# A change to a kernel

A Trainium2 kernel in raw Bass. Each change is traced through the code before it is run; then its result is given, and at the end why.

## The inputs

From the reference program:

~~~python
D_MODEL = 1024
BATCH = 1
SEQ = 512
DEPTH = 1
GRID_W = 64
CTX_LEN = 256
EPS = 1e-6
NA_HEADS = 8
HEAD_DIM = 64
NA_WIDTH = NA_HEADS * HEAD_DIM
NA_ROWS = 8
NA_COLS = 16
ROPE_THETA = 10000.0
SSD_HEADS = 8
SSD_HEAD_DIM = 64
SSD_WIDTH = SSD_HEADS * SSD_HEAD_DIM
SSD_GROUPS = 2
SSD_STATE = 128
SSD_CONV = 3
SSD_CHUNK = 128
GN = SSD_GROUPS * SSD_STATE
XBC_WIDTH = SSD_WIDTH + 2 * GN
MIX_WIDTH = NA_WIDTH + SSD_WIDTH
IN_WIDTH = 3 * NA_WIDTH + SSD_WIDTH + XBC_WIDTH + 2 * SSD_HEADS
D_FF = 2816
FFN_CONV = 3
N_MIXERS = 2
ATT_Q_HEADS = 16
ATT_KV_HEADS = 4
ATT_GROUP = ATT_Q_HEADS // ATT_KV_HEADS
ATT_HEAD_DIM = 64
WINDOW = 128
ATT_BLOCK = 128
REL_BUCKETS = 32
REL_MAX_DIST = 128
RET_HEADS = 4
RET_QK_DIM = D_MODEL // RET_HEADS
RET_V_DIM = 2 * RET_QK_DIM
RET_CHUNK = 128
ROPE_BASE = 10000.0
FFN_HIDDEN = -(-8 * D_MODEL // (3 * 256)) * 256
_drawn_inputs = setup_inputs
def setup_inputs(seed=0):
    out = dict(first_inputs(seed))
    for name, value in second_inputs(seed + 1).items():
        if name != "x":
            out[name + "_2"] = value
    return out
def setup_inputs(seed=0):
    import zlib
    import numpy as np
    out = dict(_drawn_inputs(seed))
    spreads = {}
    factors = {'ctx': 17.372,
     'rpb': 7.085,
     'ssd_conv_b': 8.0,
     'ssd_d': 8.0,
     'ffn_conv_b': 8.0,
     'att_sink_2': 8.0,
     'mix_norm_pre_2': 4.493,
     'mix_norm_post_2': 3.291,
     'ffn_norm_pre_2': 3.019,
     'ffn_norm_post_2': 4.415,
     'c_ctx': 5.075}
    for name, (base, spread) in spreads.items():
        noise = np.random.default_rng([zlib.crc32(name.encode()), seed]).standard_normal(out[name].shape)
        drawn = base * np.exp(spread * noise) if base else spread * noise
        out[name] = __import__('jax').numpy.asarray(drawn.astype(out[name].dtype))
    for name, factor in factors.items():
        out[name] = (out[name] * factor).astype(out[name].dtype)
    return out
~~~

## The kernel

This version passes the check below. Parts that the changes do not touch are left out, as marked.

~~~python
from contextlib import ExitStack
import concourse.bass as bass
import numpy as np
from concourse import mybir
ALU = mybir.AluOpType
ACT = mybir.ActivationFunctionType
F32 = mybir.dt.float32
F32R = mybir.dt.float32r
AX_X = mybir.AxisListType.X
P = 128
D = 1024
DC = D // P
S = 512
CTX = 256
ROWS = 8
EPS = 1e-6
# ... lines 17 to 26 left out
B_QKV, B_O, B_UP2, B_DOWN2, B_END = 49, 55, 59, 81, 92
KINDS = [("k", j) for j in range(4)] + [("v", j) for j in range(4)] + [("xs", j) for j in range(4)] \
    + [("b", 0), ("b", 1), ("c", 0), ("c", 1)] + [("z", j) for j in range(3)] + [("q", j) for j in range(4)] + [("z", 3)]
COLS = {"q": 0, "k": 512, "v": 1024, "z": 1536, "xs": 2048, "b": 2560, "c": 2816}
N_CTX = 14
DT_COL = 3072
KEY_COL = [0, 8, 24, 32]
VARIANT = [0, 1, 1, 2]
VAR_AT = [16, 8, 0]
WT = 48
PCOL, _at = {}, 0
for _n, _w in [("norm1", 8), ("norm2", 8), ("final", 8), ("mixpre", 8), ("mixpost", 8), ("ffnpre", 8),
               ("ffnpost", 8), ("ssdnorm", 4), ("conv", 32), ("d", 4), ("fconv", 4 * FC), ("adab", 48),
               ("adab2", 48), ("cvec", 16), ("c2", 8), ("sink", 16), ("dtb", 16), ("alog", 16), ("relb", 16)]:
    PCOL[_n] = (_at, _w)
# ... lines 42 to 48 stand in the diff
ARENA = 28672
A_HCTX, A_ACC1, A_VT, A_VCT, A_XSCT, A_BCT = 0, 2048, 6144, 8192, 9216, 10240
A_KT, A_KCT, A_X, A_XST, A_BT, A_CT, A_COS, A_SIN, A_TMP = 10752, 12800, 13824, 17920, 19968, 20992, 22016, 22528, 23040
A_QT, A_ZT, A_CON2, A_HCH = 13824, 25088, 17920, 13824
A_VCTX, A_VKEY, A_DTRAW, A_XTOK, A_BTOK, A_ROW1 = 0, 2048, 1024, 6144, 27136, 27136
A_PROB, A_PT = [9216, 9728, 10240, 1024], [23552, 22016]
A_HIN, A_XW, A_STATE, A_XDT, A_CS, A_CB, A_E = 2048, [23040, 24576], 1024, 0, 10240, 14336, 22016
A_XR, A_HID, A_ROW2, A_T, A_SQ = 0, 4096, 15360, 21504, 23552
A2_PT, A2_BIAS, A2_Q, A2_K, A2_PROB = 2048, 5120, 8192, 16384, 20480
A_PROW, A_TURN, A_XN, A_JUNK, A_XRT = 0, 2048, 16384, 20480, 24576
A_OVER = 8192
A_ASIDE = {57: 0, 58: 4096, 90: 8192, 91: 12288}
class Chain:
    def __init__(self, eng, sem):
        self.eng, self.sem, self.n, self.turn = eng, sem, 0, 0
# ... lines 64 to 72 left out
def build(nc, T):
    es = ExitStack()
    with es:
        def sb(name, shape, dt=F32):
            return es.enter_context(nc.sbuf_tensor(name, shape, dt))
        def sem(name):
            return es.enter_context(nc.semaphore(name))
        ps = [es.enter_context(nc.psum_tensor(f"bank{i}", [P, 512], F32)) for i in range(8)]
        w_raw = [sb(f"w_raw{s}", [P, BLK]) for s in range(2)]
        w_hi = [sb(f"w_hi{s}", [P, BLK], F32R) for s in range(2)]
        w_lo = [sb(f"w_lo{s}", [P, BLK], F32R) for s in range(2)]
        h_hi = sb("h_hi", [P, DC, S], F32R)
        h_lo = sb("h_lo", [P, DC, S], F32R)
        ada = sb("ada_ring", [P, 2 * BLK])
        par = sb("params", [P, NPAR])
        con = sb("constants", [P, NCON])
        wdt = sb("w_dt", [P, DC * 16])
# ... lines 90 to 96 stand in the diff
        over = sb("arena_rounded", [P, 16384], F32R)
        sb("arena_end", [P, ARENA - A_OVER - 16384])
        def view(tensor, at, *dims):
            v = tensor[:, at:at + int(np.prod(dims))]
            if len(dims) == 2:
                return v.rearrange("p (a b) -> p a b", b=dims[1])
            if len(dims) == 3:
                return v.rearrange("p (a b c) -> p a b c", b=dims[1], c=dims[2])
            return v
        def view4(tensor, at, a, b, c):
            return tensor[:, at:at + a * b * c].rearrange("p (a b c) -> p a b c", b=b, c=c)
        def A(at, *dims):
            return view(arena, at, *dims)
        def par_(name, rows=P):
            return par[0:rows, PCOL[name][0]:PCOL[name][0] + PCOL[name][1]]
        def con_(name):
            return con[:, CCOL[name][0]:CCOL[name][0] + CCOL[name][1]]
# ... lines 114 to 119 stand in the diff
        mod2 = view(small, 104, 48)
        silu_c2, gain3, gain4 = view(small, 152, DC), view(small, 160, DC), view(small, 168, DC)
        post1, post2 = view(small, 176, DC), view(small, 184, DC)
        neg_max, row_sum, row_inv, sink_e = (view(small, 192 + 16 * k, 16) for k in range(4))
        neg_a = small[:, 368:384]
        neg_sink, sink_in, ctx_top = view(small, 256, 16), view(small, 272, 16), view(small, 288, 16)
        dtok = view(small, 520, 6, 32)
        cscol = view(small, 712, 2, 48)
        tmp48 = view(small, 808, 2, 48)
        wend = view(small, 904, 2, 48)
        par_in, con_in, x_in, ctx_in, wdt_in, x_again, cs_in, con2_in = map(sem, (
            "par_in", "con_in", "x_in", "ctx_in", "wdt_in", "x_again", "cs_in", "con2_in"))
        raw_in = [sem(f"raw_in{s}") for s in range(2)]
        ada_in = [sem(f"ada_in{s}") for s in range(2)]
# ... lines 134 to 138 left out
        ctx_done, ctx_free = sem("ctx_done"), sem("ctx_free")
# ... lines 140 to 146 left out
        dt_done, dt_act, dt_dve = sem("dt_done"), sem("dt_act"), sem("dt_dve")
# ... lines 148 to 162 left out
                                              "ptr", "pt_act", "pt_dve", "pv", "ohi", "olo")}
        sd = {n: sem(f"ssd_{n}") for n in ("tr", "tok", "cs", "col", "wend", "xw", "st", "stf", "cb", "cbf", "bc",
                                           "diff", "dmin", "dexp", "e", "bcf", "m", "y", "yf", "yz", "sq", "mean", "root", "yn", "hi", "lo")}
        brow_dram = nc.dram_tensor("bias_rows", (16, 512), F32, kind="Internal").ap()
        copies_dram = nc.dram_tensor("bias_copies", (16, P, 512), F32, kind="Internal").ap()
        block = es.enter_context(nc.Block())
        row_slot = [ada[:, 0:BLK], ada[:, BLK:], A(A_ACC1, BLK), A(A_ACC1 + BLK, BLK)]
        X, XR, HC = A(A_X, DC, S), A(A_XR, DC, S), A(A_HCTX, DC, CTX)
        row1, row2 = A(A_ROW1, 1024), A(A_ROW2, 1024)
        HID = A(A_HID, FC, S)
        q1, kT, kcT, vcT = view4(arena, A_QT, 4, 2, S), A(A_KT, 4, S), A(A_KCT, 4, CTX), A(A_VCT, 4, CTX)
        xsT, xscT, bT, bcT, cT, zT = (A(A_XST, 4, S), A(A_XSCT, 4, CTX), A(A_BT, 2, S), A(A_BCT, 2, CTX),
                                      A(A_CT, 2, S), A(A_ZT, 4, S))
        vkey, vctx, xtok, btok = A(A_VKEY, 8, 512), A(A_VCTX, 2, 512), A(A_XTOK, 6, 512), A(A_BTOK, 6, 256)
# ... lines 177 to 183 stand in the diff
        aside = {b: (over[:, at:at + BLK], over[:, at + BLK:at + 2 * BLK]) for b, at in A_ASIDE.items()}
        def high_aside(act, b):
            act.wait_ge(raw_in[b % 2], 16 * (b // 2 + 1))
            nc.scalar.activation(aside[b][0], w_raw[b % 2][:], ACT.Copy).then_inc(hi_done, 1)
        def low_aside(pool, b):
            pool.wait_ge(hi_done, b + 1)
            for q in range(4):
                part = slice(q * 512, q * 512 + 512)
                last = nc.gpsimd.tensor_tensor(aside[b][1][:, part], w_raw[b % 2][:, part], aside[b][0][:, part], ALU.subtract)
            last.then_inc(lo_done, 1)
        def load_ada(eng, src, c, off=0):
            eng.wait_ge(ada_used, c - 1 + off)
            s = c % 2
            eng.dma_start(ada[:, s * BLK:(s + 1) * BLK], src).then_inc(ada_in[s], 16)
# ... lines 198 to 202 left out
        def high(act, b, off=0, used=None):
# ... lines 204 to 206 left out
            nc.scalar.activation(w_hi[b % 2][:], w_raw[b % 2][:], ACT.Copy).then_inc(hi_done, 1)
        def low(pool, b, off=0, used=None):
# ... lines 209 to 211 left out
            for q in range(4):
                part = slice(q * 512, q * 512 + 512)
                last = nc.gpsimd.tensor_tensor(w_lo[b % 2][:, part], w_raw[b % 2][:, part], w_hi[b % 2][:, part], ALU.subtract)
            last.then_inc(lo_done, 1)
        def chunk_products(b, ft, bank, k, first=0, final=DC - 1):
            hi, lo = (w[b % 2][:, :].rearrange("p (f k n) -> p f k n", f=2, k=DC) for w in (w_hi, w_lo))
            for m, (w, x) in enumerate(((hi, h_hi), (hi, h_lo), (lo, h_hi))):
# ... lines 219 to 241 left out
        def down_products(pe, b, off, gslot, bank_free=None):
            pe.wait_ge(lo_done, b + 1 + off)
            hi, lo = (w[b % 2][:, :].rearrange("p (k f n) -> p k f n", k=2, f=DC) for w in (w_hi, w_lo))
            def product(k, f):
                for m, (w, x) in enumerate(((hi, h_hi), (hi, h_lo), (lo, h_hi))):
# ... lines 247 to 263 left out
        def row_product(w, slot, k, t, h, start, stop):
            part, cols = slice(t * P, t * P + P), slice(512 * h, 512 * h + 512)
            for m, (x, n) in enumerate(((h_hi, 0), (h_lo, 0), (h_hi, 1))):
# ... lines 267 to 286 left out
        def squares(act, r, c, src, buf, n=S, scale=1.0):
# ... lines 288 to 291 left out
        def add_squares(dve, r, c, buf, n=S):
# ... lines 293 to 303 left out
        def mean(pe, r, buf, bank, n=S):
            pe.wait_ge(sq_used, 8 * r + 8)
            s = buf[:, 2, 0:n] if r != 1 else tmp[:, 3, 0:n]
            for t in range(n // P):
                last = nc.tensor.matmul(ps[bank][:, t:t + 1], s[:, t * P:(t + 1) * P], con_("mean")[:, 0:1], start=True, stop=True)
            last.then_inc(mean_done, 1)
        def mean_head(pe, r, buf, bank):
            pe.wait_ge(sq_used, 8 * r + 7)
            for t in range(4):
                nc.tensor.matmul(ps[bank][:, t:t + 1], buf[:, 2, t * P:(t + 1) * P], con_("mean")[:, 0:1], start=t == 0, stop=False)
        def mean_last(pe, r, buf, bank):
            pe.wait_ge(sq_done, 8 * r + 8)
            for t in range(4):
                last = nc.tensor.matmul(ps[bank][:, t:t + 1], buf[:, 1, t * P:(t + 1) * P], con_("mean")[:, 0:1], start=False, stop=t == 3)
# ... lines 318 to 320 left out
        def sqrt_table():
            nc.scalar.activation(warm, con_("eps"), ACT.Sqrt)
        def root(act, r, bank, n=S, eps="eps"):
            act.wait_ge(mean_done, r + 1)
            nc.scalar.activation(rcol[r], ps[bank][:, 0:n // P], ACT.Sqrt, bias=con_(eps)).then_inc(root_done, 1)
# ... lines 326 to 328 left out
        def spread(pe, r, bank, n=S, of=None):
            if of is None:
                pe.wait_ge(scale_done, r + 1)
            col = rcol[r] if of is None else of
            for t in range(n // P):
                last = nc.tensor.matmul(ps[bank][:, t * P:(t + 1) * P], col[:, t:t + 1].to_broadcast([P, P]), ident, start=True, stop=True)
            return last
        def affine(act, m, gain, shift, xn, hb, aside=None, turned=None):
            for c in range(DC):
# ... lines 338 to 340 left out
                if c == 0 and m in (1, 2):
                    nc.scalar.activation(h_hi[:, c, :], src, ACT.Identity, bias=shift(c), scale=gain(c)).then_inc(aff_done, 1)
                    continue
                nc.scalar.activation(h_hi[:, c, :], src, ACT.Identity, bias=shift(c), scale=gain(c))
# ... lines 345 to 350 left out
        def normalise(dve, link, m, src, xn, hb, bank, gain, shift, aside=None):
            for c in range(DC + 1):
# ... lines 353 to 360 left out
                if c >= 1:
                    dve.wait_ge(aff_done, 8 * m + c)
                    nc.vector.tensor_tensor(h_lo[:, c - 1, :], hb[:, (c - 1) % 2, :], h_hi[:, c - 1, :],
                                            ALU.subtract).then_inc(h_low, 1)
                if c == 4 and aside:
                    aside()
        SQ1, SQ2, SQF = A(A_TMP, 3, 512), A(A_SQ, 3, 512), view(ada, 0, 3, 512)
# ... lines 368 to 374 left out
        wdt_ready, hctx_scaled, xr_done, v2_done, v2_free, mod2_ready, wdt_h = map(sem, (
            "wdt_ready", "hctx_scaled", "xr_done", "v2_done", "v2_free", "mod2_ready", "wdt_h"))
# ... lines 377 to 400 left out
        def attention1_pe(pe, turns):
# ... lines 402 to 409 left out
            def turn(G, odd):
# ... lines 411 to 416 left out
                for kb in range(4):
                    part = slice(kb * 128, (kb + 1) * 128)
                    last = nc.tensor.transpose(ps[TURN1[u % 4]][:, part], prob1[u % 4][:, part], ident)
# ... lines 420 to 441 left out
        def out1(G, odd):
            j, t = G // 4, G % 4
            rows, at = slice(64 * odd, 64 * odd + 64), 128 * odd
            hi, lo = (h[rows, j:j + 1, :].rearrange("p a (r t c) -> p (a t) r c", r=ROWS, t=4)[:, t] for h in (h_hi, h_lo))
            return hi, lo, ps[7][rows, at:at + 128].rearrange("p (r c) -> p r c", r=ROWS)
        def attention1_act(act, turns):
# ... lines 448 to 455 left out
            def copy(G, odd):
# ... lines 457 to 462 left out
                nc.scalar.activation(pt1[G % 2][:, :, 128 * odd:128 * odd + 128],
                                     ps[TURN1[u % 4]][:, :].rearrange("p (k q) -> p k q", k=4), ACT.Copy).then_inc(s["pt"], 1)
            def out_high(G):
                act.wait_ge(s["pv"], G + 1)
                for odd in range(2):
                    hi, lo, src = out1(G, odd)
                    nc.scalar.activation(hi, src, ACT.Copy).then_inc(s["ohi"], 1)
# ... lines 470 to 479 left out
        def attention1_dve(dve, turns):
            s = at1
            def top(G, odd):
                j, t, u = G // 4, G % 4, 2 * G + odd
                local = ps[SCORE1[u % 3]][:, 0:256].rearrange("p (r c) -> p r c", r=ROWS)
                at, col = VAR_AT[VARIANT[t]], slice(u % 16, u % 16 + 1)
                dve.wait_ge(s["scores"], u + 1)
                nc.vector.tensor_tensor(local, local, mask[:, VARIANT[t]], ALU.add).then_inc(s["top"], 1)
                nc.vector.tensor_reduce(ctx_top[:, col], ps[SCORE1[u % 3]][:, 256:512], AX_X, ALU.min).then_inc(s["top"], 1)
                dve.wait_ge(s["top"], 2 * u + 2)
                nc.vector.tensor_tensor_reduce(out=local, in0=local, in1=bias_w[:, :, 2 * j + odd, at:at + 32], scale=-1.0,
                                               scalar=ctx_top[:, col], op0=ALU.add, op1=ALU.min,
                                               accum_out=neg_max[:, col]).then_inc(s["nmax"], 1)
# ... lines 493 to 496 left out
            def out_low(G):
                for odd in range(2):
                    dve.wait_ge(s["ohi"], 2 * G + odd + 1)
                    hi, lo, src = out1(G, odd)
                    nc.vector.tensor_tensor(lo, src, hi, ALU.subtract).then_inc(s["olo"], 1)
            for G in turns:
# ... lines 503 to 509 left out
                if G in (5, 7, 9, 11):
# ... lines 511 to 514 left out
                    last = nc.vector.tensor_tensor(w_lo[1][:, part], w_raw[1][:, part], w_hi[1][:, part], ALU.subtract)
# ... lines 516 to 524 left out
        q2, k2 = view(over, A2_Q - A_OVER, QH, 512), view4(over, A2_K - A_OVER, 4, 2, 512)
        b2 = view4(arena, A2_BIAS, 2, 4, 384)
        prob2, pt2 = A(A2_PROB, 8, 384), view4(arena, A2_PT, 2, 3, 512)
        vt2, vtok2 = view(ada, 0, 2, 512), view4(ada, 1024, 4, 4, 64)
# ... lines 529 to 538 left out
        def attention2_pe(pe, ahead):
# ... lines 540 to 549 left out
            def turn(G, hq):
# ... lines 551 to 556 left out
                for kb in range(hi - lo):
                    part = slice(kb * 128, (kb + 1) * 128)
                    last = nc.tensor.transpose(ps[hq][:, part], prob2[:, (4 * G + hq) % 8, part], ident)
# ... lines 560 to 603 left out
        def attention2_act(act, ahead):
# ... lines 605 to 614 left out
            def copy(G, hq):
# ... lines 616 to 621 left out
                nc.scalar.activation(pt2[:, G % 2, 0:n, place2(hq):place2(hq) + 128],
                                     ps[hq][:, 0:128 * n].rearrange("p (k q) -> p k q", k=n), ACT.Copy).then_inc(s["pt_act"], 1)
            def out_high(G):
                act.wait_ge(s["pv"], G + 1)
                nc.scalar.activation(out2(G, h_hi), ps[7][:, 0:256].rearrange("p (a n) -> p a n", a=2), ACT.Copy).then_inc(s["ohi"], 1)
# ... lines 627 to 661 left out
        def attention2_dve(dve, link, ahead):
# ... lines 663 to 684 left out
            def out_low(G):
                dve.wait_ge(s["ohi"], G + 1)
                nc.vector.tensor_tensor(out2(G, h_lo), ps[7][:, 0:256].rearrange("p (a n) -> p a n", a=2), out2(G, h_hi), ALU.subtract)\
# ... lines 688 to 730 left out
        def attention2_pool(pool):
            s = at2
            for G in range(NG):
# ... lines 734 to 740 left out
                if G in (8, 9, 10, 11):
# ... lines 742 to 744 left out
                    last = nc.gpsimd.tensor_tensor(w_lo[0][:, part], w_raw[0][:, part], w_hi[0][:, part], ALU.subtract)
# ... lines 746 to 749 left out
        decay = [view(ada, 1024 * u, 8, 128) for u in range(4)]
# ... lines 751 to 755 left out
        y_sq = ysq_buf[:, :].rearrange("p (f n) -> p f n", f=4)
        ORDER = [[4, 5, 0, 1, 2], [5, 4, 3, 2, 1]]
        AFTER = [[None, 0, 1, 2, 3], [None, 3, 2, 1, 0]]
        tri = [trif, trib]
# ... lines 760 to 791 left out
        def ssd_pe(pe):
# ... lines 793 to 801 left out
            def sums(c):
# ... lines 803 to 808 left out
                for d in range(2):
# ... lines 810 to 812 left out
                    for h in range(HEADS):
                        col = dtok[:, c, 16 + 8 * d + h:17 + 8 * d + h]
                        last = nc.tensor.matmul(ps[1 + 2 * d + h // 4][:, (h % 4) * 128:(h % 4 + 1) * 128],
                                                col.to_broadcast([P, P]), tri[d], start=True, stop=True)
# ... lines 817 to 836 left out
            def y_mean(c):
                pe.wait_ge(sd["sq"], c + 1)
                for f in range(4):
                    last = nc.tensor.matmul(ps[7][:, c:c + 1], y_sq[:, f, :], con_("mean512")[:, 0:1], start=f == 0, stop=f == 3)
                last.then_inc(sd["mean"], 1)
# ... lines 842 to 863 left out
        def y_spread(pe):
            pe.wait_ge(sd["root"], 2)
            for t in range(4):
                last = nc.tensor.matmul(ps[7][:, t * P:(t + 1) * P], y_root[:, t:t + 1].to_broadcast([P, P]), ident, start=True, stop=True)
            last.then_inc(sd["root"], 1)
        def ssd_act(act):
# ... lines 870 to 889 left out
            act.wait_ge(sd["mean"], 4)
            nc.scalar.activation(y_root, ps[7][:, 0:4], ACT.Sqrt, bias=con_("eps")).then_inc(sd["root"], 1)
            for hp in range(4):
                act.wait_ge(sd["yn"], hp + 1)
                nc.scalar.activation(h_hi[:, 4 + hp, :], xsT[:, hp, :], ACT.Copy).then_inc(sd["hi"], 1)
        def y_squares(act, c):
            act.wait_ge(sd["yz"], c + 1)
            if c:
                act.wait_ge(sd["mean"], c)
            nc.scalar.activation(y_sq, chunk_of(xsT, c), ACT.Square).then_inc(sd["sq"], 1)
        def ssd_dve(dve, link):
# ... lines 901 to 914 left out
            def exponents(n):
# ... lines 916 to 928 left out
                for half in range(2):
                    col = cscol[:, d, c * 8 + 4 * half:c * 8 + 4 * half + 4].unsqueeze(2).to_broadcast([P, 4, 128])
                    last = nc.vector.tensor_tensor(decay[n % 4][:, 4 * half:4 * half + 4, :],
                                                   ps[1 + 2 * d + half][:, :].rearrange("p (h i) -> p h i", h=4), col, ALU.subtract)
# ... lines 933 to 960 left out
            for hp in range(5):
# ... lines 962 to 964 left out
                if hp:
                    dve.wait_ge(sd["hi"], hp)
                    nc.vector.tensor_tensor(h_lo[:, 3 + hp, :], xsT[:, hp - 1, :], h_hi[:, 3 + hp, :], ALU.subtract)\
                        .then_inc(sd["lo"], 1)
        @block.sync
        def _(sp):
            sp.dma_start(par[:], T["par"]).then_inc(par_in, 16)
            for k in range(8):
# ... lines 973 to 975 left out
                if k == 1:
                    sp.dma_start(con[:], T["con"]).then_inc(con_in, 16)
                    sp.dma_start(wdt[:], T["wdt"]).then_inc(wdt_in, 16)
                if k == 3:
                    sp.dma_start(X, T["x"].rearrange("p (c n) -> p c n", c=DC)).then_inc(x_in, 16)
                if k == 5:
                    sp.dma_start(HC, T["ctx"].rearrange("p (c n) -> p c n", c=DC)).then_inc(ctx_in, 16)
# ... lines 983 to 986 left out
            sp.dma_start(arena[:, A_COS:A_COS + 1024], T["cs"]).then_inc(cs_in, 16)
            sp.wait_ge(h_low, 8)
            sp.dma_start(arena[0:32, A_CON2:A_CON2 + 1024], T["con2"]).then_inc(con2_in, 16)
# ... lines 990 to 1038 left out
                    load_block(sp, 59 + u, 2 * i)
            load_block(sp, 91)
            for t in range(4):
                sp.wait_ge(add_left, 4 + t + 1)
                sp.dma_start(T["out"][:, t, 0:512], XRT[:, t, 0:512]).then_inc(out_done, 16)
                sp.wait_ge(add_right, 4 + t + 1)
                sp.dma_start(T["out"][:, t, 512:D], XRT[:, t, 512:D]).then_inc(out_done, 16)
            sp.wait_ge(out_done, 16 * 8)
        @block.gpsimd
        def _(pool):
            def lows(b0, blocks):
                with pool.Fori(0, blocks // 2) as i:
                    low(pool, b0, 2 * i)
                    low(pool, b0 + 1, 2 * i)
            low(pool, 0)
            low(pool, 1)
            lows(2, 2)
            lows(4, 4)
            pool.wait_ge(ctx_done, N_CTX)
            nc.gpsimd.memset(A(A_QT, 4096), 0.0).then_inc(at1["zero"], 1)
            lows(8, B_OUT - 8)
            low(pool, B_OUT)
            attention1_pool(pool)
            ssd_pool()
            lows(B_OUT + 2, 32)
            def plain_sum(f):
                pool.wait_ge(sqf_done, f + 1)
                if f == 0:
                    nc.gpsimd.tensor_copy(SQF[:, 2, :], SQF[:, 0, :]).then_inc(sqf_used, 1)
                else:
                    pool.wait_ge(sqf_used, f)
                    nc.gpsimd.tensor_tensor(SQF[:, 2, :], SQF[:, 2, :], SQF[:, f % 2, :], ALU.add).then_inc(sqf_used, 1)
            low(pool, B_DOWN + 8)
            low(pool, B_DOWN + 9)
            for f in range(3):
                plain_sum(f)
            low(pool, B_DOWN + 10)
# ... lines 1076 to 1098 left out
        def _(pe):
            pe.wait_ge(silu_done, 1)
            for k in range(8):
# ... lines 1102 to 1105 left out
                if k == 5:
                    pe.wait_ge(con_in, 16)
                    mean(pe, 0, SQ1, 4)
                if k == 6:
                    spread(pe, 0, 4).then_inc(scale_out, 1)
            mean(pe, 1, SQ1, 5, CTX)
            pe.wait_ge(row_out, 1)
            rows = A(A_ACC1, 2048)
            for f in range(16):
                last = nc.tensor.transpose(ps[6][:, 2 * f:2 * f + 2], rows[0:2, f * 128:(f + 1) * 128], ident[0:2, 0:2])
            last.then_inc(modt_done, 1)
            spread(pe, 1, 5, CTX).then_inc(scale_out, 1)
            for k in range(DC):
                last = nc.tensor.matmul(ps[2 + k // 4][:, k % 4 * P:(k % 4 + 1) * P], silu_c[:, k, 0:1].to_broadcast([P, P]), ident,
                                        start=True, stop=True)
            last.then_inc(row1_done, 1)
            def ctx_product(n, off=0):
# ... lines 1123 to 1125 left out
                for k in range(DC):
                    if n == 0 and k % 2 == 0:
                        pe.wait_ge(hctx_low, k // 2 + 1)
                    for m, (w, x) in enumerate(((hi, hc_hi), (hi, hc_lo), (lo, hc_hi))):
                        last = nc.tensor.matmul(ps[4 + n % 2][:, 0:CTX], w[:, n % 2, k, :], x[:, k, :], start=k == 0 and m == 0, stop=k == DC - 1 and m == 2)
                last.then_inc(ctx_done, 1)
# ... lines 1132 to 1158 left out
            def turn_group(k):
                if k >= 2:
                    pe.wait_ge(tr_out, k - 1)
                if k == 0:
                    pe.wait_ge(tile_free, 8)
                    pe.wait_ge(brow_sb, 1)
                if k == 8:
                    pe.wait_ge(tap_silu, TAPS_OF_XS)
                if k == 12:
                    pe.wait_ge(dt_act, 1)
                if k == 16:
                    pe.wait_ge(tap_silu, TAPS_OF_BCT)
                for m, src in enumerate(TR[k][0]):
                    last = nc.tensor.transpose(ps[6 + k % 2][:, m * 128:(m + 1) * 128], src, ident)
                last.then_inc(tr_done, 1)
            def dt_products():
# ... lines 1175 to 1191 stand in the diff
                nc.tensor.matmul(ps[5][:, 0:48], trif, dtok[:, :, 16:24], start=True, stop=True)
                nc.tensor.matmul(ps[5][:, 48:96], trib, dtok[:, :, 24:32], start=True, stop=True)
                nc.tensor.matmul(ps[5][:, 96:192], ones, dtok[:, :, 16:32], start=True, stop=True).then_inc(sd["cs"], 1)
            for n in range(4, 22):
                w_in_tile(n, ctx=n < N_CTX)
                for k in TR_AFTER.get(n, ()):
                    turn_group(k)
                if n == 15:
                    dt_products()
                elif n == 16:
                    turn_dt()
                elif n == 18:
                    dt_sums()
            pe.wait_ge(tile_free, 20)
# ... lines 1206 to 1269 left out
            for k in range(DC):
                last = nc.tensor.matmul(ps[5 + k // 4][:, k % 4 * P:(k % 4 + 1) * P], silu_c2[:, k:k + 1].to_broadcast([P, P]), ident,
# ... lines 1272 to 1288 left out
            for t in range(4):
                last = nc.tensor.matmul(ps[4][:, 4 + t:5 + t], SQF[:, 2, t * P:(t + 1) * P], con_("mean")[:, 0:1], start=True, stop=True)
# ... lines 1291 to 1298 left out
            def turn_residual(f):
# ... lines 1300 to 1302 left out
                for t in range(4):
                    last = nc.tensor.transpose(ps[(4, 5, 7, 6)[f % 4]][:, t * P:(t + 1) * P], XR[:, f, t * P:(t + 1) * P], ident)
# ... lines 1305 to 1313 left out
            for j in range(4):
                pe.wait_ge(xrt_out, (5, 6, 8, 8)[j])
                for f in range(4):
                    at = 4 * (j % 2) + f
                    last = nc.tensor.matmul(ps[4 + j][:, f * P:(f + 1) * P], (post1, post2)[j // 2][:, at:at + 1].to_broadcast([P, P]), ident,
# ... lines 1319 to 1323 left out
            for t in range(4):
                for f in range(2):
                    at = (t % 2) * 256 + f * 128
                    last = nc.tensor.transpose(ps[4 + t // 2][:, at:at + 128], vt2[:, f, t * 128:(t + 1) * 128], ident)
# ... lines 1328 to 1352 left out
            def turn_normed(f, ts):
                for t in ts:
                    last = nc.tensor.transpose(ps[4 + f % 4][:, t * P:(t + 1) * P], XN[:, t, f * P:(f + 1) * P], ident)
# ... lines 1356 to 1419 left out
        def _(act):
# ... lines 1421 to 1427 left out
            for c in range(DC):
                squares(act, 1, c, HC[:, c, :], SQ1, CTX)
            act.wait_ge(con_in, 16)
            root(act, 0, 4)
            nc.scalar.activation(final_eps, par_("final"), ACT.Square).then_inc(root_final, 1)
            act.wait_ge(root_final, 1)
            nc.scalar.activation(final_eps, final_eps, ACT.Sqrt, bias=con_("eps")).then_inc(root_final, 1)
            high(act, 0)
            high(act, 1)
            act.wait_ge(ada_used, 8)
            for j in range(4):
                last = nc.scalar.activation(A(A_ACC1, 2048)[0:2, j * 512:(j + 1) * 512], ps[j][0:2, :], ACT.Copy)
            last.then_inc(row_out, 1)
            root(act, 1, 5, CTX)
# ... lines 1442 to 1448 stand in the diff
                act.wait_ge(hctx_high, 2 * c + 1)
                nc.scalar.activation(HC[:, c, :], HC[:, c, :], ACT.Identity, bias=mod1[:, c, 1:2],
                                     scale=gain1[:, c, 1:2]).then_inc(hctx_high, 1)
            taps = 0
            for n, (kind, j) in enumerate(KINDS):
                if n == 5:
                    load_ada(act, T["ada1"][10], 10)
                if 5 <= n < 15:
                    c = 2 * n + 1 if n < 9 else n + 9
                    load_ada(act, T["ada1"][c], c)
                if n == 8:
                    act.wait_ge(brow_out, 16)
                if kind in ("xs", "b", "c"):
                    m = {"xs": 0, "b": 4, "c": 6}[kind] + j
                    todo = [({"xs": xsT, "b": bT, "c": cT}[kind], ps[n % 4][:, :], tmp[:, 2, :], half_used, tile_free)]
                    if n < N_CTX:
                        todo.append(({"xs": xscT, "b": bcT}[kind], ps[4 + n % 2][:, 0:CTX], tmp[:, 3, 0:CTX], ctx_done, ctx_free))
                    for dst, src, buf, made, summed in todo:
                        act.wait_ge(made, n + 1)
                        if taps:
                            act.wait_ge(tap_silu, taps)
                        taps += 1
                        nc.scalar.activation(buf, src, ACT.Identity, bias=conv[:, 3, m:m + 1],
                                             scale=conv[:, 1, m:m + 1]).then_inc(tap_done, 1)
                        act.wait_ge(summed, n + 1)
                        nc.scalar.activation(dst[:, j, :], buf, ACT.Silu).then_inc(tap_silu, 1)
                if kind == "v":
                    act.wait_ge(half_used, n + 1)
                    act.wait_ge(tile_free, n)
                    for t in range(4):
                        last = nc.scalar.activation(v_win[t][:, j, :].rearrange("p (r c) -> p r c", r=ROWS),
                                                    tokens(ps[n % 4][:, :], KEY_COL[t], 32), ACT.Copy)
# ... lines 1481 to 1488 stand in the diff
                    nc.scalar.activation(dt_col[1], dt_col[1], ACT.Exp).then_inc(dt_act, 1)
                    act.wait_ge(dt_dve, 3)
                    nc.scalar.activation(dt_col[3], dt_col[2], ACT.Ln).then_inc(dt_act, 1)
                if n == 23:
                    attention1_act(act, range(1, 2))
                if kind == "z":
                    act.wait_ge(half_used, n + 1)
                    act.wait_ge(tile_free, n)
                    nc.scalar.activation(zT[:, j, :], ps[n % 4][:, :], ACT.Silu).then_inc(tile_free, 1)
                if kind == "q":
                    act.wait_ge(half_used, n + 1)
                    act.wait_ge(tile_free, n - 1)
                    act.wait_ge(tap_silu, taps)
                    for q in range(4):
                        to, of = slice(32 * q, 32 * q + 32), slice(32 * (q ^ 1), 32 * (q ^ 1) + 32)
                        last = nc.scalar.activation(tmp[to, 2 + j % 2, :], ps[n % 4][of, :], ACT.Copy)
                    last.then_inc(rot_done, 1)
                for k in TR_AFTER.get(n, ()):
# ... lines 1507 to 1509 left out
                    nc.scalar.activation(TR[k][1], ps[6 + k % 2][:, :], ACT.Copy).then_inc(tr_out, 1)
# ... lines 1511 to 1514 left out
                if kind == "q" and j == 1:
                    act.wait_ge(sd["col"], 1)
# ... lines 1517 to 1537 left out
            def glu(b0, f0, conv_taps, n):
# ... lines 1539 to 1542 left out
                for t in range(2):
                    act.wait_ge(low_chunks_read, n)
                    nc.scalar.activation(h_hi[:, 2 * t:2 * t + 2, :], HID[:, 2 * t:2 * t + 2, :], ACT.Copy).then_inc(g_hi, 1)
                gate(b0, f0, conv_taps, 21)
            def hidden_high(chunk, slot):
                nc.scalar.activation(h_hi[:, slot:slot + 2, :], HID[:, chunk, :], ACT.Copy).then_inc(g_hi, 1)
# ... lines 1549 to 1579 left out
            for k in range(2):
                act.wait_ge(row2_done, 1)
                nc.scalar.activation(row2[:, 512 * k:512 * k + 512], ps[5 + k][:, :], ACT.Copy).then_inc(row2_out, 1)
# ... lines 1583 to 1602 left out
            root(act, 3, 4, eps="epseps")
            high(act, B_QKV + 1)
            act.wait_ge(mod2_ready, 1)
            def residual_root():
                act.wait_ge(res_mean, 1)
                nc.scalar.activation(res_col, ps[4][:, 4:8], ACT.Sqrt, bias=con_("eps")).then_inc(res_root, 1)
            affine(act, 2, lambda c: gain3[:, c:c + 1], lambda c: mod2[:, c:c + 1], XN2, HB2, residual_root)
            def qk_highs(n):
                act.wait_ge(half_used, 2 * B_QKV + n + 1)
                if n < 2:
                    for k in range(4):
                        to, of = slice(64 * (k % 2), 64 * (k % 2) + 64), slice(64 * (k // 2), 64 * (k // 2) + 64)
                        last = nc.scalar.activation(k2[to, 2 * n + k // 2, 0, :], ps[n % 4][of, :], ACT.Copy)
                else:
                    for k in range(2):
                        last = nc.scalar.activation(q2[0:64, 2 * (n - 4) + k, :], ps[n % 4][64 * k:64 * k + 64, :], ACT.Copy, scale=0.125)
# ... lines 1619 to 1623 left out
            def residual_rows(f):
                act.wait_ge(xrt_ps, f + 1)
                nc.scalar.activation(XRT[:, :, f * P:(f + 1) * P], ps[(4, 5, 7, 6)[f % 4]][:, :].rearrange("p (t n) -> p t n", t=4), ACT.Copy)\
# ... lines 1627 to 1637 left out
            for j in range(4):
                act.wait_ge(prow_ps, j + 1)
                nc.scalar.activation(prow[j // 2][:, 512 * (j % 2):512 * (j % 2) + 512], ps[4 + j][:, :], ACT.Copy).then_inc(prow_out, 1)
# ... lines 1641 to 1654 left out
            def y_statistic(q, t):
                squared = junk if q < 4 else junk_end
                for h in range(2):
                    act.wait_ge(o_done, 2 * q + h + 1)
                    col = 2 * t + h
                    nc.scalar.activation(squared[:, h, :], ps[col][:, :], ACT.Square, accum_out=y_part[:, col:col + 1]).then_inc(o_sq, 1)
# ... lines 1661 to 1664 left out
            def x_statistic(t):
# ... lines 1666 to 1672 left out
                nc.scalar.activation(XN[:, t, 512:D], XRT[:, t, 512:D], ACT.Copy, scale=x_inverse[:, t:t + 1]).then_inc(xn_right, 1)
# ... lines 1674 to 1698 left out
        def _(dve):
# ... lines 1700 to 1726 left out
            for c in range(DC):
                add_squares(dve, 1, c, SQ1, CTX)
# ... lines 1729 to 1736 left out
            nc.vector.scalar_tensor_tensor(out=gain1, in0=mod1[:, 8:16, :], scalar=1.0,
                                           in1=par_("norm1").unsqueeze(2).to_broadcast([P, 8, 2]), op0=ALU.add,
                                           op1=ALU.mult).then_inc(mod_ready, 1)
            for c in range(DC):
                dve.wait_ge(aff_done, c + 1)
                nc.vector.tensor_tensor(h_lo[:, c, :], HB1[:, c % 2, :], h_hi[:, c, :], ALU.subtract).then_inc(h_low, 1)
                if c == 1:
                    dve.wait_ge(scale_out, 2)
                    nc.vector.tensor_tensor(HC, HC, ps[5][:, 0:CTX].unsqueeze(1).to_broadcast([P, DC, CTX]), ALU.mult).then_inc(hctx_scaled, 1)
                if c in (3, 5):
                    k = (c - 3) // 2
                    dve.wait_ge(row1_done, 1)
                    nc.vector.tensor_copy(row1[:, 512 * k:512 * k + 512], ps[2 + k][:, :]).then_inc(row1_out, 1)
            for c in range(0, DC, 2):
# ... lines 1751 to 1757 stand in the diff
                if turned is not None:
                    dve.wait_ge(rot_done, turned + 1)
                nc.vector.scalar_tensor_tensor(out=tmp[:, 0, :], in0=src[:, :], scalar=scale, in1=cosT, op0=ALU.mult, op1=ALU.mult)
                if turned is None:
                    for q in range(4):
                        to, of = slice(32 * q, 32 * q + 32), slice(32 * (q ^ 1), 32 * (q ^ 1) + 32)
                        last = nc.vector.scalar_tensor_tensor(out=tmp[to, 1, :], in0=src[of, :], scalar=scale, in1=sinT[to],
                                                              op0=ALU.mult, op1=ALU.mult)
                    link(last)
                    nc.vector.tensor_tensor(dst, tmp[:, 0, :], tmp[:, 1, :], ALU.add).then_inc(tile_free, 1)
                    return
                link(nc.vector.scalar_tensor_tensor(out=tmp[:, 1, :], in0=tmp[:, 2 + turned % 2, :], scalar=scale, in1=sinT,
                                                    op0=ALU.mult, op1=ALU.mult))
                for odd in range(2):
# ... lines 1772 to 1775 left out
            def dt_step(j):
                r = dt_col
                if j == 0:
# ... lines 1779 to 1782 left out
                    dve.wait_ge(dt_act, 3)
# ... lines 1784 to 1786 left out
                    nc.vector.tensor_tensor(r[1], r[1], r[3], ALU.subtract).then_inc(dt_dve, 1)
                elif j == 1:
                    dve.wait_ge(dt_dve, 3)
                    dve.wait_ge(dt_act, 4)
# ... lines 1791 to 1797 left out
                elif j == 2:
# ... lines 1799 to 1801 left out
                    for d in range(2):
                        last = nc.vector.tensor_tensor(tmp48[:, d, :].rearrange("p (c h) -> p c h", c=6), tot[:, d],
                                                       cscol[:, d, :].rearrange("p (c h) -> p c h", c=6), ALU.subtract)
                    last.then_inc(sd["col"], 1)
            taps = 0
            for n, (kind, j) in enumerate(KINDS):
# ... lines 1808 to 1810 left out
                bank, cbank = ps[n % 4], ps[4 + n % 2][:, 0:CTX]
                if n and kind != "v":
                    dve.wait_ge(tile_free, n)
                if n < N_CTX and kind in "kv":
                    dve.wait_ge(ctx_done, n + 1)
# ... lines 1816 to 1829 left out
                elif kind in ("xs", "b", "c"):
# ... lines 1831 to 1833 left out
                    outer_taps(tmp[:, 2, :], bank, conv, slice(m, m + 1), S, tile_free)
                    if n < N_CTX:
                        taps += 1
                        dve.wait_ge(tap_done, taps)
                        outer_taps(tmp[:, 3, 0:CTX], cbank, conv, slice(m, m + 1), CTX, ctx_free)
# ... lines 1839 to 1872 left out
            def hidden_low(n, chunk, slot):
                dve.wait_ge(g_hi, n)
                nc.vector.tensor_tensor(h_lo[:, slot:slot + 2, :], HID[:, chunk, :], h_hi[:, slot:slot + 2, :], ALU.subtract)\
                    .then_inc(g_split, 1)
            def gated(u, i=0):
                j, buf, bank = 2 * i + u, HB2[:, u % 2, :], 2 * (u % 2)
                dve.wait_ge(tap_done, 14 + u + 1 + 2 * i)
                outer_taps(buf, ps[bank], fconv, bass.ds(j, 1), S, tile_free)
# ... lines 1881 to 1934 left out
            for n in range(12):
# ... lines 1936 to 1939 left out
                if n < 2:
                    dve.wait_ge(qk_high, n + 1)
                    for k in range(4):
                        to, of = slice(64 * (k % 2), 64 * (k % 2) + 64), slice(64 * (k // 2), 64 * (k // 2) + 64)
                        last = nc.vector.tensor_tensor(k2[to, 2 * n + k // 2, 1, :], bank[of, :], k2[to, 2 * n + k // 2, 0, :], ALU.subtract)
                elif n < 4:
                    last = nc.vector.tensor_copy(vt2[:, n - 2, :], bank[:, :])
                else:
                    dve.wait_ge(qk_high, n - 1)
                    for k in range(2):
                        last = nc.vector.scalar_tensor_tensor(out=q2[64:128, 2 * (n - 4) + k, :], in0=bank[64 * k:64 * k + 64, :], scalar=0.125,
                                                              in1=q2[0:64, 2 * (n - 4) + k, :], op0=ALU.mult, op1=ALU.subtract)
# ... lines 1952 to 1958 left out
            def add_row(q, t, post):
                dve.wait_ge(o_sq, 2 * q + 1)
                nc.vector.tensor_scalar(y_mean[:, t:t + 1], y_part[:, 2 * t:2 * t + 1], 1.0 / D, EPS, ALU.mult, ALU.add).then_inc(o_bias, 1)
# ... lines 1962 to 1973 left out
            def right_square(t):
# ... lines 1975 to 1979 left out
                nc.vector.tensor_scalar(x_mean[:, t:t + 1], x_part[:, 2 * t + 1:2 * t + 2], 1.0 / D, EPS, ALU.mult, ALU.add).then_inc(x_bias, 1)
# ... lines 1981 to 1993 left out
            for c in range(DC):
                dve.wait_ge(aff_done, 24 + c + 1)
                nc.vector.tensor_tensor(h_lo[:, c, :], HB2[:, c % 2, :], h_hi[:, c, :], ALU.subtract).then_inc(h_low, 1)
# ... lines 1997 to 2013 left out
            hidden_low(22, slice(20, 22), 4)
            for t in range(4):
                add_row(4 + t, t, prow[1])
def t5_bucket(rel):
    nb = BUCKETS // 2
    exact = nb // 2
    n = np.abs(rel)
    nf = np.maximum(n, 1).astype(np.float32)
    ratio = np.log(nf / np.float32(exact)) / np.float32(np.log(MAX_DIST / exact))
    large = np.minimum(exact + (ratio * np.float32(nb - exact)).astype(np.int32), nb - 1)
    return np.where(rel > 0, nb, 0) + np.where(n < exact, n, large)
def constants():
    i = np.arange(P)
    f32 = np.float32
# ... lines 2028 to 2034 stand in the diff
        start = np.clip(qc - NA_COLS // 2, 0, 64 - NA_COLS)
        kc = KEY_COL[t] + np.arange(32)
        inside = (kc[None] >= start[:, None]) & (kc[None] < start[:, None] + NA_COLS)
        mask[:, VARIANT[t]] = np.where(np.tile(inside, (8, 1)), 0.0, NEG).astype(f32)[:, None, :]
    tok = np.arange(S)
    freqs = f32(10000.0) ** (-np.arange(16, dtype=f32) / f32(16))
    ang = np.concatenate([(tok // 64).astype(f32)[:, None] * freqs, (tok % 64).astype(f32)[:, None] * freqs], axis=1)
    cos, sin = np.cos(ang).T.astype(f32), np.sin(ang).T.astype(f32)
    cs = np.concatenate([np.tile(cos, (4, 1)), np.concatenate([-sin, sin, -sin, sin])], axis=1)
    rel = np.arange(512) - 255
    inside = np.abs(rel) <= WINDOW
    con2 = np.zeros((32, 1024), f32)
    con2[:, :512] = (t5_bucket(rel)[None] == np.arange(BUCKETS)[:, None]) & inside[None]
    con2[:, 512:] = np.where(inside, 0.0, NEG)[None]
    return con, mask.reshape(P, 768), cs, con2
def kernel(**inputs):
# ... lines 2051 to 2072 left out
    wdt = w_in[:, DT_COL:].reshape(DC, P, 16).transpose(1, 0, 2).reshape(P, DC * 16)
# ... lines 2074 to 2079 left out
    p = {
# ... lines 2081 to 2088 left out
        "cvec": np.stack([cols(a["c"][0]), cols(a["c_ctx"])], axis=2).reshape(P, 16), "c2": cols(a["c_2"][0]),
# ... lines 2090 to 2102 left out
    arrays = {
        "w": w, "wdt": wdt, "ada1": ada1, "ada2": ada2, "par": par, "rpb": rpb, "con": con, "mask": mask, "cs": cs, "con2": con2,
        "x": a["x"][0].T.reshape(DC, P, S).transpose(1, 0, 2).reshape(P, DC * S),
        "ctx": a["ctx"][0].T.reshape(DC, P, CTX).transpose(1, 0, 2).reshape(P, DC * CTX),
# ... lines 2107 to 2114 left out
    return np.ascontiguousarray(out.transpose(1, 0, 2).reshape(S, D))[None]
~~~

## The check

Each version is built for the chip and then run in the instruction-level simulator with its race detector on. The run must end, and the outputs must be finite and agree with the reference within bounds. A version can fail by a data race, a semaphore race, a deadlock, NaN or inf, wrong values, a read of memory that it has not written, or a refusal by the build. The simulator fills memory that was never written with NaN and refuses most reads of bytes that still belong to an earlier tile.

## Change 1, to the kernel above

~~~diff
--- before.py
+++ after.py
@@ -42,7 +42,7 @@
     _at += _w
 NPAR = _at
 CCOL, _at = {}, 0
-for _n, _w in [("ident", 128), ("trif", 128), ("trib", 128), ("ones", 128), ("mean", 128), ("mean512", 128), ("eps", 1), ("epseps", 1)]:
+for _n, _w in [("ident", 128), ("trif", 128), ("trib", 128), ("ones", 128), ("mean", 128), ("mean512", 128), ("eps", 1), ("epseps", 1), ("sumtwo", 16)]:
     CCOL[_n] = (_at, _w)
     _at += _w
 NCON = _at
@@ -90,7 +90,7 @@
         small = sb("small", [P, 1024])
         cdec = sb("chunk_decay", [P, 96])
         ysq_buf = sb("y_squares", [P, S])
-        wdt_hi, wdt_lo = sb("w_dt_hi", [P, DC * 16], F32R), sb("w_dt_lo", [P, DC * 16], F32R)
+        wdt_hl = sb("w_dt_parts", [P, DC * 32], F32R)
         with nc.sbuf_tensor("arena", [P, ARENA], F32) as arena:
             pass
         sb("arena_start", [P, A_OVER])
@@ -114,6 +114,7 @@
         ident, trif, trib, ones = con_("ident"), con_("trif"), con_("trib"), con_("ones")
         conv = par_("conv").rearrange("p (t n) -> p t n", t=4)
         fconv = par_("fconv").rearrange("p (t n) -> p t n", t=4)
+        wdt_parts = view(wdt_hl, 0, DC, 32)
         silu_c, mod1, gain1 = view(small, 0, DC, 2), view(small, 16, 16, 2), view(small, 48, DC, 2)
         modb = view(small, 64, 32)
         gain2 = view(small, 96, DC)
@@ -177,7 +178,7 @@
         cosT, sinT, tmp = A(A_COS, S), A(A_SIN, S), A(A_TMP, 4, 512)
         mask = ada[:, 3072:3840].rearrange("p (v r c) -> p v r c", v=3, r=8)
         bias_w = ada[:, 0:3072].rearrange("p (r h c) -> p r h c", h=NA_HEADS, r=8)
-        dtraw, dt_col = arena[0:16, A_DTRAW:A_DTRAW + S + CTX], [view(ysq_buf, 96 * k, 6, 16) for k in range(4)]
+        dtraw, dt_col = arena[0:32, A_DTRAW:A_DTRAW + S + CTX], [view(ysq_buf, 96 * k, 6, 16) for k in range(4)]
         onehot, negrow, brow = (arena[0:32, A_CON2:A_CON2 + 512], arena[0:16, A_CON2 + 512:A_CON2 + 1024],
                                 arena[0:16, A_CON2 + 1024:A_CON2 + 1536])
         hc_hi, hc_lo = view(over, A_HCH - A_OVER, DC, CTX), view(over, A_HCH - A_OVER + DC * CTX, DC, CTX)
@@ -1175,17 +1176,18 @@
                 pe.wait_ge(wdt_ready, 1)
                 pe.wait_ge(tr_out, 12)
                 for k in range(DC):
-                    col = slice(16 * k, 16 * k + 16)
-                    for m, (w, x) in enumerate(((wdt_hi, h_hi), (wdt_hi, h_lo), (wdt_lo, h_hi))):
-                        nc.tensor.matmul(ps[6][0:16, :], w[:, col], x[:, k, :], start=k == 0 and m == 0, stop=k == DC - 1 and m == 2)
+                    for m, x in enumerate((h_hi, h_lo)):
+                        nc.tensor.matmul(ps[6][0:32, :], wdt_parts[:, k, :], x[:, k, :], start=k == 0 and m == 0, stop=k == DC - 1 and m == 1)
                 for k in range(DC):
-                    last = nc.tensor.matmul(ps[7][0:16, 0:CTX], wdt[:, 16 * k:16 * k + 16], HC[:, k, :], start=k == 0, stop=k == DC - 1)
+                    for m, x in enumerate((hc_hi, hc_lo)):
+                        last = nc.tensor.matmul(ps[7][0:32, 0:CTX], wdt_parts[:, k, :], x[:, k, :], start=k == 0 and m == 0,
+                                                stop=k == DC - 1 and m == 1)
                 last.then_inc(dt_done, 1)
             def turn_dt():
                 pe.wait_ge(dt_act, 1)
                 pe.wait_ge(ctx_free, N_CTX)
                 for c in range(6):
-                    last = nc.tensor.transpose(ps[4][:, 16 * c:16 * c + 16], dtraw[:, c * 128:(c + 1) * 128], ident[0:16, 0:16])
+                    last = nc.tensor.matmul(ps[4][:, 16 * c:16 * c + 16], dtraw[:, c * 128:(c + 1) * 128], con_("sumtwo")[0:32, :], start=True, stop=True)
                 last.then_inc(sd["tr"], 1)
             def dt_sums():
                 pe.wait_ge(sd["tok"], 1)
@@ -1442,7 +1444,7 @@
             act.wait_ge(mod_ready, 1)
             affine(act, 0, lambda c: gain1[:, c, 0:1], lambda c: mod1[:, c, 0:1], None, HB1)
             act.wait_ge(wdt_in, 16)
-            nc.scalar.activation(wdt_hi[:], wdt[:], ACT.Copy).then_inc(wdt_h, 1)
+            nc.scalar.activation(wdt_parts[:, :, 0:16], wdt[:].rearrange("p (k n) -> p k n", k=DC), ACT.Copy).then_inc(wdt_h, 1)
             act.wait_ge(hctx_scaled, 1)
             for c in range(DC):
                 nc.scalar.activation(hc_hi[:, c, :], HC[:, c, :], ACT.Identity, bias=mod1[:, c, 1:2], scale=gain1[:, c, 1:2]).then_inc(hctx_high, 1)
@@ -1481,8 +1483,8 @@
                     last.then_inc(tile_free, 1)
                 if kind == "z" and j == 0:
                     act.wait_ge(dt_done, 1)
-                    nc.scalar.activation(dtraw[:, 0:S], ps[6][0:16, :], ACT.Copy)
-                    nc.scalar.activation(dtraw[:, S:], ps[7][0:16, 0:CTX], ACT.Copy).then_inc(dt_act, 1)
+                    nc.scalar.activation(dtraw[:, 0:S], ps[6][0:32, :], ACT.Copy)
+                    nc.scalar.activation(dtraw[:, S:], ps[7][0:32, 0:CTX], ACT.Copy).then_inc(dt_act, 1)
                 if kind == "z" and j == 1:
                     nc.scalar.activation(neg_a, par_("alog"), ACT.Exp).then_inc(dt_act, 1)
                     act.wait_ge(dt_dve, 1)
@@ -1751,7 +1753,7 @@
                 dve.wait_ge(hctx_high, 2 * c + 4)
                 nc.vector.tensor_tensor(hc_lo[:, c:c + 2, :], HC[:, c:c + 2, :], hc_hi[:, c:c + 2, :], ALU.subtract).then_inc(hctx_low, 1)
             dve.wait_ge(wdt_h, 1)
-            nc.vector.tensor_tensor(wdt_lo[:], wdt[:], wdt_hi[:], ALU.subtract).then_inc(wdt_ready, 1)
+            nc.vector.tensor_tensor(wdt_parts[:, :, 16:32], wdt[:].rearrange("p (k n) -> p k n", k=DC), wdt_parts[:, :, 0:16], ALU.subtract).then_inc(wdt_ready, 1)
             dve.wait_ge(con2_in, 16)
             dve.wait_ge(cs_in, 16)
             def rope(src, dst, scale, turned=None):
@@ -2028,7 +2030,8 @@
     trif = (i[:, None] <= i[None, :]).astype(f32)
     con = np.concatenate([np.eye(P, dtype=f32), trif, np.ascontiguousarray(trif.T), np.ones((P, P), f32),
                           np.full((P, P), 1.0 / D, f32), np.full((P, P), 1.0 / 512, f32),
-                          np.full((P, 1), EPS, f32), np.full((P, 1), EPS * EPS, f32)], axis=1)
+                          np.full((P, 1), EPS, f32), np.full((P, 1), EPS * EPS, f32),
+                          (i[:, None] % 16 == np.arange(16)[None, :]).astype(f32)], axis=1)
     mask = np.zeros((P, 3, 8, 32), f32)
     for t in range(4):
         qc = 16 * t + np.arange(16)
~~~

### Trace

1. The diff, hunk by hunk:
- `CCOL` gains `sumtwo`, 16 columns, so `NCON` grows by 16.
- `wdt_hi` and `wdt_lo` (128 columns each) become `wdt_hl`, 256 columns F32R.
- `wdt_parts` is a `[P, 8, 32]` view of it.
- `dtraw` grows from partitions 0..15 to 0..31, arena columns 1024..1791.
- `dt_products` makes two products per k into `ps[6][0:32]`. The context half reads `hc_hi` and `hc_lo` into `ps[7][0:32, 0:CTX]` in place of `wdt` and `HC`.
- `turn_dt` becomes a matmul against `sumtwo[0:32]` into `ps[4]`.
- ACT writes `wdt_parts[:, :, 0:16]`, and ACT copies 32 rows into `dtraw`.
- DVE writes `wdt_parts[:, :, 16:32]`.
- The host appends the `sumtwo` block to `con`.

2. Constants. Is `sumtwo` at the column that the host fills? The widths before it are 6*128 + 1 + 1 = 770. The host concatenates six 128-wide blocks, two single columns, then a 16-wide block, so it starts at 770 and `NCON` is 786. Its value is 1 where `i % 16 == n`. Over rows 0..31, each column n therefore has ones at rows n and n+16. The DMA `con[:] <- T["con"]` covers all 786 columns, and PE waits `con_in` at k == 5 of its first loop. This closes.

3. Space. The split weights occupy 2 * 128 = 256 columns before and 8 * 32 = 256 after. `con` grows by 64 bytes per partition. The printed lines do not allow a full total, and the growth is small.

4. Weight halves. Are both written before PE reads them? ACT waits `wdt_in` 16, writes columns 0..15 of every k and increments `wdt_h`. DVE waits `wdt_h` 1, subtracts into columns 16..31 and increments `wdt_ready`. PE runs `pe.wait_ge(wdt_ready, 1)` first. The shapes are `[P, 8, 16]` on every operand, starting at partition 0. Every byte has a writer before the read, and the two slices are disjoint.

5. Arithmetic of the token half. Output row n is the high weight times (h_hi + h_lo), and row n+16 is the low weight times the same sum. The old form omitted low times low; the new one includes it. `start` is set at k = 0, m = 0 and `stop` at k = 7, m = 1, giving 16 matmuls in one group on bank 6. The output is 512 fp32 columns, one bank. The K of `turn_dt` is 32: `dtraw[0:32, c*128:(c+1)*128]` as stationary gives 128 output partitions, and `sumtwo[0:32, 16]` gives 16 columns, matching `ps[4][:, 16c:16c+16]`. The sum of rows n and n+16 is the wanted raw value. `start=True` for each c clears written bits only, and no data of earlier columns is lost by the Trainium skill's PSUM page. The values close.

6. `dtraw` rows 16..31. Do they overwrite something live? Columns 1024..1791 lie in `A_HCTX` (0..2047), formerly `HC`. `HC` is read by ACT for `hc_hi`, rewritten by ACT, then read by DVE for `hc_lo`. DVE increments `wdt_ready` after a wait on `wdt_h`, with the `hc_lo` instructions earlier on its queue. ctx_product for n = 0 also waits on `hctx_low` up to 4, so those reads finished long before `dt_done`. `vctx` ends at column 1024 and `vkey` starts at 2048. Closed.

7. Context half. Are `hc_hi` and `hc_lo` still alive at the new read? They are `view(over, A_HCH - A_OVER, DC, CTX)` and the next 2048 columns. `A_HCH` is 13824, so they occupy arena columns 13824..15871 and 15872..17919. Before the change, the last printed PE reads of them are in `ctx_product`, for n = 0..13 (`ctx=n < N_CTX`, `N_CTX` = 14), each ending in `last.then_inc(ctx_done, 1)`.

8. Who writes there next? `A_QT` is also 13824. The GPSIMD stream has `pool.wait_ge(ctx_done, N_CTX)` followed by `nc.gpsimd.memset(A(A_QT, 4096), 0.0)`, columns 13824..17919: exactly all of `hc_hi` and `hc_lo`. The wait is met when tile 13 has finished its context product, `ctx_done` = 14.

9. When does `dt_products` run? The PE loop calls it at `if n == 15`, after tiles 14 and 15. Neither has a context product, so `ctx_done` stays at 14. The memset has been permitted since tile 13. The old context product read `HC` at columns 0..2047, outside the memset, so the old wait was sufficient. The new 16 matmuls read inside it.

10. Could another wait order them? The printed waits of `dt_products` are `wdt_ready` 1 (DVE) and `tr_out` 12 (ACT). Neither comes from GPSIMD after the memset. Weight blocks hold two tiles, so tiles 14 and 15 use block 7, whose low part is made by `lows(4, 4)`, before the memset. Block 8 comes from `lows(8, ...)` after it and is needed first by tile 16, later than `dt_products`. In the other direction, memset after read, the only condition is `ctx_done` 14, reached too early; `dt_done` is not waited on by the pool. The omitted lines of `w_in_tile` cannot make the memset wait for the later read. On a chip, an order the other way would only make PE read zeros.

11. Result of the overlap. By likely timing, the memset runs during tiles 14 and 15, so on a chip the context dt would come from zeros and the numbers would be wrong too. The two accesses are on different engines, one is a write, and no semaphore in the printed code connects them, so the race detector meets the pair.

12. Forecast: the weight packing, constant block and summed transpose hold. The decisive fault is the read of `hc_hi`/`hc_lo` at n == 15 against the GPSIMD memset released at `ctx_done` 14. It is unordered on every schedule and should be reported as a data race.

Verdict before the run: it fails with a data race (chance of passing: 4 in 100).

### Result

The version failed with a data race.

~~~text
RaceCondition: Single-core race (core 0)
READ(arena_rounded) without proper synchronization with prior op WRITE(arena) which is Pool instruction #38, but this READ is only synchronized with Pool instructions through #37.
Prior Instruction I-357 :  PL Memset wait:S[ctx_done]>=14 out=[dt.float32@arena_set+13824:[[28672, 128], [1, 4096]]] mode=Const constant=0  update:S[att1_zero]++1
Current Instruction I-1746 :  PE Matmult out=[dt.float32@bank7_set:[[512, 32], [1, 256]]] in=[dt.float32r@arena_rounded_set+5632:[[16384, 128], [1, 256]], dt.float32r@w_dt_parts_set:[[256, 128], [1, 32]]] start_tensor_calc=True stop_tensor_calc=False tile_size=(128, 32) tile_position=(0, 0) 
~~~

## Trying a fix

Steps 7 to 10 found this. Pool instruction #38 is the memset at arena column 13824, released by `ctx_done` 14. The PE read at `arena_rounded` 5632 is 8192 + 5632 = 13824, `hc_hi` chunk 0. The memset must also wait for `dt_done`, on the last context matmul.

~~~diff
--- before.py
+++ after.py
@@ -1057,4 +1057,5 @@
             lows(4, 4)
             pool.wait_ge(ctx_done, N_CTX)
+            pool.wait_ge(dt_done, 1)
             nc.gpsimd.memset(A(A_QT, 4096), 0.0).then_inc(at1["zero"], 1)
             lows(8, B_OUT - 8)
~~~

`dt_done` rises once, on the last of the 16 context matmuls, so every read of `hc_hi` and `hc_lo` precedes the memset. Tiles up to 15 need blocks up to 7, whose lows come before the wait, and the q tiles start at 19, so no cycle shows. The risks are a left-out load behind block 8's low that PE needs before `dt_products`, and values that the race hid. Space is unchanged. Chance of passing: 88 in 100.

The patched version passed the check.

The pass confirms that the added wait closes the race and that no deadlock follows; it was not run on a chip. The patch cures the fault and keeps the whole change. Since Pool works in order, the memset and the lows from block 8 on can no longer overlap tiles 14 and 15 or `dt_products`. The older `ctx_done` wait is now redundant but harmless. The forecast named its guess at left-out loads as a risk.

## Why change 1 failed

The deciding rule, from the message and the Trainium skill's account of independent engines, is that a buffer's reuse must be ordered after its last reader. Before the change the context half of the dt products read `HC` in columns 0 to 2047, so `ctx_done` 14 covered every read of the two views. The skill's TensorE page says matmuls complete in program order, so `dt_done` covers the earlier context products too. A chip would be harmed: zeros could replace the context operand.

The trace in hindsight. The forecast of a data race was right. Steps 7 to 9 decided it, and they hold. Step 10 rested partly on the left-out lines of `w_in_tile`; the message settles that doubt for the order from memset to read, and for the other order it shows that the memset was not held back in that run. The wrong values of step 11 are likely, but no run showed them. The pass of the patched version also supports, in the simulator, the closures on the packed weights, `sumtwo` and the wider `dtraw`.

To carry over. When a change makes an instruction read another buffer, find who next overwrites that buffer and check that the overwrite is ordered after the new read, and not only after the former last one.
